# A change to a kernel

A Trainium2 kernel in Tile for eight cores. Each change is traced through the code before it is run; then its result is given, and at the end why.

## The inputs

From the reference program:

~~~python
D_MODEL = 1024
BATCH = 1
SEQ = 2048
DEPTH = 1
HEAD_DIM = D_MODEL // 16
A_HEADS = 4
IDX_HEADS = 4
IDX_DIM = HEAD_DIM
TOPK_MAX = 256
B_HEADS = 4
DIFF_DH = HEAD_DIM // 2
C_HEADS = 8
C_CONFIGS = ((128, 1), (512, 4), (2048, 16))
C_BLOCK = 128
Q_BLOCK = 128
MIX_WIDTH = (A_HEADS + B_HEADS + C_HEADS) * HEAD_DIM
FF_DIM = -(-8 * D_MODEL // (3 * 256)) * 256
DEEPNORM_ALPHA = (2 * DEPTH) ** 0.25
DEEPNORM_BETA = (8 * DEPTH) ** -0.25
LN_EPS = 1e-5
IN_SIZES = (A_HEADS * HEAD_DIM, HEAD_DIM, HEAD_DIM,
            IDX_HEADS * IDX_DIM, IDX_DIM, IDX_HEADS,
            B_HEADS * 2 * DIFF_DH, B_HEADS * 2 * DIFF_DH, B_HEADS * HEAD_DIM,
            C_HEADS * HEAD_DIM, C_HEADS * HEAD_DIM, C_HEADS * HEAD_DIM)
IN_COLS = sum(IN_SIZES)
kernel_name = 'hybrid_dsa_diff_dilated_deepnorm'
_first_inputs = setup_float32
_narrow_inputs = setup_float32
~~~

The reference program's inputs, by name, type and shape, before any split over the cores:

~~~text
x: bfloat16 [1, 2048, 1024]
w_in: bfloat16 [1, 1024, 3012]
w_o: bfloat16 [1, 1024, 1024]
lam: bfloat16 [1, 4, 32]
subln_g: bfloat16 [1, 64]
ln1_g: bfloat16 [1, 1024]
ln1_b: bfloat16 [1, 1024]
w_gate: bfloat16 [1, 1024, 2816]
w_up: bfloat16 [1, 1024, 2816]
w_down: bfloat16 [1, 2816, 1024]
ln2_g: bfloat16 [1, 1024]
ln2_b: bfloat16 [1, 1024]
~~~

## The kernel

This version passes the check below. Parts that the changes do not touch are left out, as marked.

~~~python
import numpy as np
import ml_dtypes
from concourse import mybir
import concourse.bass as bass
from concourse.libnrt import PhysicalAddress
from concourse.replica_groups import get_dma_mask_from_physical, logical_to_physical_core_id
from concourse.kernels.custom_comms.mesh import tile_mesh_alltoall_device, tile_mesh_allgather_device
BF = mybir.dt.bfloat16
F32 = mybir.dt.float32
F16 = mybir.dt.float16
A = mybir.AluOpType
ACT = mybir.ActivationFunctionType
GROUPS = [list(range(8))]
NEG = -1e30
N_BISECT = 14
ALPHA = 2.0 ** 0.25
LN_EPS = 1e-5
LAMBDA_INIT = 0.8 - 0.6
def input_shard_spec():
    return {}
def _tables():
    bf = ml_dtypes.bfloat16
# ... lines 23 to 28 left out
    def qa(slope, tt):
        h, l = tt - tt % 128, tt % 128
        o = np.zeros((5,) + tt.shape)
        o[0], o[1], o[2], o[3] = slope, slope, -slope * h, -slope * l
        return o
# ... lines 34 to 36 left out
    qA = np.stack([np.stack([qa(8.0 * 2.0 ** (-2.0 * (h + 1)), own + r) for h in range(4)], axis=1) for r in range(8)])
# ... lines 38 to 54 left out
class _Arena:
    def __init__(self, pool, limit, sfx):
        self.pool, self.limit, self.items, self.sfx = pool, limit, [], sfx
    def add(self, name, shape, dtype, start, end, bufs=1):
        n = int(np.prod(shape[1:])) * mybir.dt.size(dtype)
        self.items.append([name, shape, dtype, start, end, bufs, -(-n // 32) * 32 * bufs])
    def place(self):
        rng = np.random.RandomState(0)
        best = None
        for trial in range(200):
            jit = rng.uniform(0.6, 1.4, len(self.items)) if trial else np.ones(len(self.items))
            order = sorted(range(len(self.items)), key=lambda i: (-(self.items[i][4] - self.items[i][3] >= 9), -self.items[i][6] * jit[i]))
            placed, out, top = [], {}, 0
            for i in order:
                name, shape, dtype, s, e, bufs, n = self.items[i]
                off = 0
                for o, m, s2, e2 in sorted(placed):
                    if s <= e2 and s2 <= e and off < o + m:
                        if off + n <= o:
                            break
                        off = o + m
                placed.append((off, n, s, e))
                top = max(top, off + n)
                out[name] = (shape, dtype, bufs, off)
            if best is None or top < best[0]:
                best = (top, out)
            if top <= self.limit:
                break
        assert best[0] <= self.limit, (best[0], self.limit)
        self.where = best[1]
    def tile(self, name):
        shape, dtype, bufs, off = self.where[name]
        return self.pool.tile(list(shape), dtype, name=name + self.sfx, tag=name + self.sfx, bufs=bufs, offset=off)
def kernel(tc, ins, outs):
# ... lines 89 to 92 left out
    def after(dma, inst):
        tc.add_manual_dep(dma.ins, inst.ins.name, dep, reason="pace")
# ... lines 95 to 102 left out
    ps = es.enter_context(tc.tile_pool(name="psum", bufs=1, space=bass.MemoryType.PSUM))
    sb = es.enter_context(tc.tile_pool(name="sb", bufs=1))
    cst = es.enter_context(tc.tile_pool(name="cst", bufs=1, side="right"))
    def mm_tile(name, shape=(128, 1024), dtype=F32):
        return ps.tile(list(shape), dtype, name=name, tag="mm", bufs=2)
    def acc_tile(name, shape=(128, 512), dtype=F32):
        return ps.tile(list(shape), dtype, name=name, tag="acc", bufs=4)
    LOAD, PROJ, VPREP, CATT, BATT, A0, BAT2, A1, OP1, FFN, END = range(11)
    def plan(slow):
        ar = _Arena(sb, 206 * 1024, "z" if slow else "")
        for name, shape, dtype, s, e, s2, e2 in (
# ... lines 114 to 136 left out
            ("gt1", (128, 2048), BF, BATT, A1, VPREP, VPREP), ("cum1", (128, 2048), F16, BATT, A1, VPREP, VPREP), ("le1", (128, 2048), BF, BATT, A1, VPREP, VPREP),
            ("maskT", (128, 16, 256), BF, BATT, A1, VPREP, A1),
            ("src40", (128, 8, 2, 64), BF, CATT, BAT2, CATT, A1), ("src41", (128, 8, 2, 64), BF, CATT, A1, CATT, A1),
            ("recv40", (128, 8, 128), BF, A0, BAT2, CATT, A1), ("recv41", (128, 8, 128), BF, BAT2, A1, CATT, A1),
# ... lines 141 to 149 left out
            ("P", (128, 1024), BF, PROJ, A1, PROJ, A1),
            ("yo", (128, 1024), BF, END, END, END, END), ("yf", (128, 1024), F32, END, END, END, END),
            *((f"every{i}", (128, 8, 256 if i % 3 == 0 else 384), BF, FFN, END, FFN, END) for i in range(6)),
            *((f"w_o{i}", (128, 4, 1024), BF, PROJ, OP1, VPREP, OP1) for i in range(2)),
            *((f"w{k}{g}", (128, 8, 512 if g < 5 else 256), BF, (CATT, CATT, BATT, BATT, OP1, FFN)[g], END, FFN, END) for g in range(6) for k in "gu"),
            *((f"wd{g}", (128, 4 if g < 5 else 2, 1024), BF, FFN, END, FFN, END) for g in range(6)),
        ):
            if slow:
                s, e = s2, e2
            if s is not None:
                ar.add(name, shape, dtype, s, e, {"P": 3, "yo": 2, "yf": 2}.get(name, 1))
        ar.place()
        return ar.tile
    ENG = mybir.EngineType
    man = tc.manual_schedule(engines={ENG.DVE, ENG.PE, ENG.Activation, ENG.SP, ENG.Pool})
    pid = nc.sync.partition_id()
    def run(slow):
        T_ = plan(slow)
        small = T_("small")
        used = [0]
        def sm(n):
            used[0] += n
            return small[:, used[0] - n:used[0]]
        masks = T_("masks")
        ident = masks[:, 0:128]
        m1 = masks[:, 128:384].rearrange("p (r i) -> p r i", r=8)
        m4 = masks[:, 384:640].rearrange("p (r i) -> p r i", r=2)
# ... lines 177 to 179 left out
        wCk = [T_("wCk0"), T_("wCk1")]
        nc.scalar.dma_start(out=ident, in_=masks_d[:, 0:128])
        x_own = x.rearrange("(i r) d -> r i d", r=8)
        for T in range(2):
# ... lines 184 to 187 left out
        qT_C, qT_B, kT_B, qA, kA = (T_(k) for k in ("qT_C", "qT_B", "kT_B", "qA", "kA"))
        kT_C = [T_(f"kT_C{z}") for z in range(3)]
        maskI = T_("maskI")
        lam = cst.tile([128, 4, 32], BF, name="lam")
        subg = cst.tile([128, 64], BF, name="subg")
# ... lines 193 to 198 left out
            def ld(o, i):
                after(nc.sync.dma_start(out=o, in_=i), inst)
# ... lines 201 to 218 left out
        ones = cst.tile([128, 1], BF, name="ones")
        nc.gpsimd.memset(ones[:], 1.0)
        VC, VB, VA = T_("VC"), T_("VB"), T_("VA")
# ... lines 222 to 225 left out
        vcp, scp = nc.vector.tensor_copy, nc.scalar.copy
        for T in range(2):
# ... lines 228 to 232 left out
        def proj(ps_ap, lhs):
            for c in range(8):
                nc.tensor.matmul(ps_ap, lhsT=lhs(c), rhs=xT[:, c, :], start=(c == 0), stop=(c == 7))
# ... lines 236 to 240 left out
        vcp(out=kvsrc[:, 0:256], in_=p0[:, 0:256])
# ... lines 242 to 249 left out
        scp(out=qiT[:].rearrange("p a b -> p (a b)"), in_=p1[:])
        wi = sm(8)
        p1w = acc_tile("p1w")
        for T in range(2):
# ... lines 254 to 256 left out
        vcp(out=wi, in_=p1w[:, 0:8])
# ... lines 258 to 262 left out
        def pair(w, o0, name):
            pg = acc_tile(name)
            for u in range(2):
                proj(pg[:, 256 * u:256 * u + 256], lambda c: w[:, c, o0 + 128 * u:o0 + 128 * u + 128])
            return pg[:].rearrange("p (j i) -> p j i", j=2)
        def proj_c(z, g):
            pgv = pair(wCk[z], 256 * g, "pg")
            for a in range(2):
                scp(out=src1[64 * z:64 * z + 64, 4 * g + a:4 * g + a + 3:2, :], in_=pgv[64 * a:64 * a + 64])
# ... lines 272 to 276 left out
        src2, src3, recv2, recv3 = (T_(k) for k in ("src2", "src3", "recv2", "recv3"))
# ... lines 278 to 280 left out
        vt1, vt4, vtb, vAt = (T_(k) for k in ("vt1", "vt4", "vtb", "vAt"))
        pcp = nc.gpsimd.tensor_copy
# ... lines 283 to 304 left out
            def fin():
                if mc >= 0:
                    nc.tensor.matmul(sp[:], lhsT=ident, rhs=maskI[:, 512 * mc:512 * mc + 512], start=False, stop=True, skip_group_check=True)
                scp(out=sc[T][:, 512 * ch:512 * ch + 512], in_=sp[:])
            return fin
        def proj_v(g):
            pgv = pair(wCv, 256 * g, "pgv")
            for a in range(2):
                scp(out=src2[0:64, 4 * g + a:4 * g + a + 3:2, :], in_=pgv[64 * a:64 * a + 64])
# ... lines 314 to 318 left out
        def proj_vb():
            pgv = pair(wB, 512, "pgb")
            for a in range(2):
                for m in range(2):
                    if m == 0:
                        scp(out=src3v[:, :, a, 0, :], in_=pgv[64 * a:64 * a + 64])
                    else:
                        pcp(out=src3v[:, :, a, 1, :], in_=src3v[:, :, a, 0, :])
            tile_mesh_alltoall_device(tc, recv3[:], src3[:], replica_groups=GROUPS)
        def proj_qa():
            p2v = pair(wA1, 0, "p2")
            for a in range(2):
                scp(out=qA[0:64, a::2, :], in_=p2v[64 * a:64 * a + 64])
        PAIRS = 6
        class Search:
            def __init__(self, T):
                self.T, self.k, self.ready = T, 0, False
                self.sh, self.sel = T_(f"sh{T}"), T_(f"sel{T}")
                self.cand, self.cnt, self.g = sm(1), sm(N_BISECT), sm(1)
            def init(self):
                T = self.T
# ... lines 340 to 346 left out
            def count(self):
                nc.vector.tensor_scalar(out=self.sel[:], in0=self.sh[:], scalar1=self.cand, scalar2=None, op0=A.is_ge, op1=A.add, accum_out=self.cnt[:, self.k:self.k + 1])
            def good(self):
                nc.vector.tensor_scalar(out=self.g, in0=self.cnt[:, self.k:self.k + 1], scalar1=256.0, scalar2=2.0 ** -self.k, op0=A.is_ge, op1=A.mult)
            def move(self):
                nc.vector.scalar_tensor_tensor(out=self.cand, in0=self.g, scalar=2.0 ** -(self.k + 1), in1=self.cand, op0=A.subtract, op1=A.add)
                self.k += 1
# ... lines 354 to 368 left out
        pairs = [PAIRS]
        def fill(n=1):
            for _ in range(n):
                todo = [se for se in (s0, s1) if se.k < N_BISECT and se.ready]
                if s0.k == N_BISECT:
                    s0.k += 1
                    s0.tail()
                    continue
                if len(todo) == 2:
                    if pairs[0] > 0:
                        pairs[0] -= 1
                    else:
                        todo = todo[:1]
                if todo:
                    for f in ("count", "good", "move"):
                        for se in todo:
                            getattr(se, f)()
                elif s1.k == N_BISECT:
                    s1.k += 1
                    s1.tail()
        def order1(dst, src, eng=vcp):
            eng(out=dst.rearrange("p (n r i) -> p n r i", n=16, r=8), in_=src.rearrange("p r (n i) -> p n r i", n=16))
        def order4(dst, src):
            d = dst.rearrange("p (o b z i) -> p o b z i", o=4, b=4, z=2)
            sv = src.rearrange("p (z o) (b i) -> p o b z i", z=2, b=4)
            for o in range(4):
                vcp(out=d[:, o], in_=sv[:, o])
        vcp(out=kiT[:].rearrange("p (i r) -> p i r", r=8), in_=kvall[:, :, 0:256].rearrange("p r i -> p i r"))
        s0, s1 = Search(0), Search(1)
        k1 = recv1[64:128]
        fin = None
        for it, (T, ch) in enumerate(((0, 0), (0, 1), (1, 0), (1, 1), (1, 2), (1, 3))):
            rls = index_qk(T, ch)
            if fin is not None:
                fin()
            if it < 2:
# ... lines 405 to 407 left out
            elif it < 4:
                proj_v(it - 2)
            else:
                proj_qk(it - 4)
            if it == 2:
                s0.init()
            if it >= 2:
                fill()
            fin = index_sum(T, ch, rls)
            if it == 3:
                vcp(out=qT_C[0:64], in_=recv1[0:64])
                order1(kT_C[0][0:64], k1)
            if it == 4:
                order4(kT_C[1][0:64], k1)
                vcp(out=kT_C[2][0:64], in_=k1.rearrange("p r i -> p (r i)"))
        def blk_keys(t, rows, kind, b):
            if kind < 2:
                return t[rows, 128 * b:128 * b + 128]
            R, par = b // 2, b % 2
            return t[rows, 256 * R + par:256 * R + 256:2]
        def vprep(dst, base, srct, rows, kind, engs, tile=acc_tile, halves=(0, 1)):
            for half in halves:
                pt = tile("vt", (128, 8, 64), BF)
                for b in range(8):
                    ap = blk_keys(srct, rows, kind, 8 * half + b)
                    nc.tensor.matmul(pt[:, b, :], lhsT=ap, rhs=ident[rows, rows], is_transpose=True, start=True, stop=True)
                engs[half](out=dst[:, base + 8 * half:base + 8 * half + 8, 0:64], in_=pt[:])
        def prep_vc():
            order1(vt1[:], recv2[0:64])
            order4(vt4[:], recv2[0:64])
            vprep(VC, 0, vt1, slice(0, 64), 0, (scp, vcp))
            vprep(VC, 16, vt4, slice(0, 64), 1, (scp, vcp))
            vprep(VC, 32, recv2[:].rearrange("p r i -> p (r i)"), slice(0, 64), 2, (scp, vcp))
            order1(vtb[:], recv3[:], pcp)
            pcp(out=vAt[64:128].rearrange("p (i r) -> p i r", r=8), in_=kvall[64:128, :, 256:512].rearrange("p r i -> p i r"))
            pcp(out=kA[0:64].rearrange("p (i r) -> p i r", r=8), in_=kvall[0:64, :, 256:512].rearrange("p r i -> p i r"))
        def prep_b():
            for g in range(2):
                vcp(out=qT_B[64 * g:64 * g + 32], in_=recv2[64:96, 4 * g:4 * g + 4])
                order1(kT_B[64 * g:64 * g + 32], recv2[96:128])
        def late_vprep(k):
            if k < 2:
                vprep(VB, 0, vtb, slice(0, 64), 0, (scp, scp), mm_tile, (k,))
            else:
                vprep(VA, 0, vAt, slice(64, 128), 0, (scp, scp), mm_tile, (k - 2,))
        w_o = [T_(f"w_o{i}") for i in range(2)]
        w3 = {"g": wg3, "u": wu3}
        wgu = {}
        def wgu_loads(g):
            out = []
            for k in "gu":
                t = wgu[k, g] = T_(f"w{k}{g}")
                out.append((t[:], w3[k][:, :, 512 * g:min(2816, 512 * g + 512)]))
            return out
        for i in range(2):
            nc.sync.dma_start(out=w_o[i][:], in_=wo3[:, 4 * i:4 * i + 4])
        loads = [] if slow else wgu_loads(0) + wgu_loads(1) + wgu_loads(2) + wgu_loads(3)
        def pace(inst, q):
            if q and inst is not None:
                o, i_ = q.pop(0)
                after(nc.sync.dma_start(out=o, in_=i_), inst)
        r69 = slice(0, 128)
        GROUPS_C = [[(0, 4 * g + u) for u in range(4)] for g in range(4)] + [[(1, 4 * g + u) for u in range(4)] for g in range(4)]
        GROUPS_C += [[(2, 8 * g + u) for u in range(8)] for g in range(2)]
        def c_qk(items):
            mm = mm_tile("cqk")
            off, spans = 0, []
            for kind, b in items:
                if kind == 0:
                    w = 32 if b < 15 else 16
                    sl = (slice(None), slice(16 * b, 16 * b + w))
                    mk, n, r = m1[:, :, 0:w], 8 * w, 8
                elif kind == 1:
                    o, bb = b // 4, b % 4
                    w = 128 if bb < 3 else 64
                    sl = (slice(o, None, 4), slice(64 * bb, 64 * bb + w))
                    mk, n, r = m4[:, :, 0:w], 2 * w, 2
                else:
                    sl = (b // 2, slice(b % 2, None, 2))
                    mk, n, r = m16, 128, 1
                o_ap = mm[:, off:off + n]
                if r > 1:
                    o_ap = o_ap.rearrange("p (r i) -> p r i", r=r)
                nc.tensor.matmul(o_ap, lhsT=blk_keys(kT_C[kind], r69, kind, b), rhs=qT_C[(r69,) + sl], start=True, stop=False)
                nc.tensor.matmul(o_ap, lhsT=ident, rhs=mk, start=False, stop=True)
                spans.append((kind, b, off, n, sl, o_ap))
                off += n
            return mm, off, spans
        def c_exp(mm, off):
            P = T_("P")
            return P, nc.scalar.activation(out=P[:, 0:off], in_=mm[:, 0:off], func=ACT.Exp, scale=0.125)
        def c_pv(ucv, P, spans):
            for kind, b, o0, n, sl, o_ap in spans:
                Pv = P[:, o0:o0 + n]
                if kind == 0:
                    w = n // 8
                    Pv = Pv.rearrange("p (r i) -> p r i", r=8)
                    for c in range(4):
                        nc.tensor.matmul(ucv[c][:, :, 16 * b:16 * b + w], lhsT=VC[:, b, 0:65], rhs=Pv[:, c::4, :],
                                         start=(b == 0), stop=False, skip_group_check=True)
                elif kind == 1:
                    o, bb = b // 4, b % 4
                    w = n // 2
                    nc.tensor.matmul(ucv[o][:, :, 64 * bb:64 * bb + w], lhsT=VC[:, 16 + b, 0:65],
                                     rhs=Pv.rearrange("p (r i) -> p r i", r=2), start=False, stop=False, skip_group_check=True)
                else:
                    R, par = b // 2, b % 2
                    nc.tensor.matmul(ucv[R % 4][:, R // 4, par::2], lhsT=VC[:, 32 + b, 0:65], rhs=Pv,
                                     start=False, stop=(R >= 4 and par == 1), skip_group_check=True)
        def c_acc():
            return [acc_tile(f"uc{c}")[0:65].rearrange("p (r i) -> p r i", r=2) for c in range(4)]
        def c_evac(ucv):
            for c in range(4):
                (scp if c % 2 else vcp)(out=W["UC"][0:65, c::4, :], in_=ucv[c])
        def c_finish():
            for T in range(2):
                pt = acc_tile("ut", (128, 8, 66), BF)
                for R in range(8):
                    nc.tensor.transpose(out=pt[:, R, 0:65], in_=W["UC"][0:65, R, 128 * T:128 * T + 128], identity=ident[0:65, 0:65])
                nc.vector.reciprocal(out=rcC[:, T, :], in_=pt[:, :, 64])
                nc.vector.tensor_tensor(out=W[f"src4{T}"][:, :, 0, :], in0=pt[:, :, 0:64],
                                        in1=rcC[:, T, :].unsqueeze(2).to_broadcast([128, 8, 64]), op=A.mult)
        B_ITEMS = [(c2, n) for c2 in range(2) for n in range(8 * c2 + 8)]
        def b_qk(c2, n):
            off = max(0, 16 * n - 128 * c2)
            mm = mm_tile("bqk", (128, 8, 128))
            for g in range(2):
                rows = slice(64 * g, 64 * g + 64)
                nc.tensor.matmul(mm[:, 4 * g:4 * g + 4, off:128], lhsT=blk_keys(kT_B, rows, 0, n),
                                 rhs=qT_B[rows, :, 128 * c2 + off:128 * c2 + 128], start=True, stop=True)
            if n >= 8 * c2:
                for g in range(2):
                    nc.tensor.matmul(mm[:, 4 * g:4 * g + 4, off:off + 16], lhsT=ident, rhs=m1[:, 4 * g:4 * g + 4, 0:16],
                                     start=False, stop=True, skip_group_check=True)
            return mm, off
        def b_exp(mm, off):
            P = T_("P")
            Pv = P[:].rearrange("p (r i) -> p r i", r=8)
            if off:
                nc.gpsimd.memset(Pv[:, :, 0:off], 0.0)
            return Pv, nc.scalar.activation(out=Pv[:, :, off:128], in_=mm[:, :, off:128], func=ACT.Exp)
        def b_pv(ub, Pv, c2, n):
            for R in range(8):
                nc.tensor.matmul(ub[R // 4][:, R % 4, 0:65], lhsT=Pv[:, R, :], rhs=VB[:, n, 0:65],
                                 start=(n == 0 and R % 4 == 0), stop=(n == 8 * c2 + 7), skip_group_check=True)
        def b_acc():
            return [acc_tile(f"ub{g}", (128, 4, 128)) for g in range(2)]
        def b_finish(ub, c2):
            for g in range(2):
                nc.vector.reciprocal(out=rcB[:, c2, 4 * g:4 * g + 4], in_=ub[g][:, :, 64])
                nc.vector.tensor_tensor(out=W[f"src4{c2}"][:, 4 * g:4 * g + 4, 1, :], in0=ub[g][:, :, 0:64],
                                        in1=rcB[:, c2, 4 * g:4 * g + 4].unsqueeze(2).to_broadcast([128, 4, 64]), op=A.mult)
        def slow_cb():
            MT = T_("MTc")
# ... lines 562 to 569 left out
            for c2, n in B_ITEMS:
                mm, off = b_qk(c2, n)
                v = mt8[:, :, 128 * c2 + off:128 * c2 + 128]
                nc.vector.tensor_tensor(out=v, in0=v, in1=mm[:, :, off:128], op=A.max)
            write_max(MT, 16, lambda j: qT_B[64 * (j // 8) + 36:64 * (j // 8) + 37, (j // 2) % 4, 128 * (j % 2):128 * (j % 2) + 128])
            fresh("UC", "src40", "src41")
            ucv = c_acc()
            for items in GROUPS_C:
                mm, off, spans = c_qk(items)
                c_pv(ucv, c_exp(mm, off)[0], spans)
            c_evac(ucv)
            c_finish()
            for c2 in range(2):
                ub = b_acc()
                for n in range(8 * c2 + 8):
                    b_pv(ub, b_exp(*b_qk(c2, n))[0], c2, n)
                b_finish(ub, c2)
        def a_qk(T, n):
            off = max(0, 16 * n - 128 * T)
            mm = acc_tile("aqk", (128, 4, 128))
            nc.tensor.matmul(mm[:, :, off:128], lhsT=blk_keys(kA, r69, 0, n), rhs=qA[r69, :, 128 * T + off:128 * T + 128], start=True, stop=False)
            nc.tensor.matmul(mm[:, :, off:128], lhsT=ident, rhs=masks_T[0][:, n, 128 * T + off:128 * T + 128].unsqueeze(1).to_broadcast([128, 4, 128 - off]),
                             start=False, stop=True)
            return mm, off
        def a_exp(S, off):
            pre = off and W["PA"] is not None
            Pv = (W["PA"][:, off // 16] if pre else T_("P")[:, 0:512]).rearrange("p (h i) -> p h i", h=4)
            if off and not pre:
                nc.gpsimd.memset(Pv[:, :, 0:off], 0.0)
            nc.scalar.activation(out=Pv[:, :, off:128], in_=S[:, :, off:128], func=ACT.Exp, scale=0.125)
            return Pv
        def a_pv(ua, Pv, T, n):
            for h in range(4):
                nc.tensor.matmul(ua[:, h, 0:65], lhsT=Pv[:, h, :], rhs=VA[:, n, 0:65],
                                 start=(n == 0 and h == 0), stop=(n == 8 * T + 7), skip_group_check=True)
        def a_finish(ua, T):
            nc.vector.reciprocal(out=rcA[:, T], in_=ua[:, :, 64])
            nc.vector.tensor_tensor(out=W["mixn"][:, T, 0], in0=ua[:, :, 0:64], in1=rcA[:, T].unsqueeze(2).to_broadcast([128, 4, 64]), op=A.mult)
        def a_pass(T, started=(), hook=lambda n: None):
            ua = acc_tile("ua", (128, 4, 128))
            nkb, q = 8 * T + 8, list(started)
            for n in range(nkb):
                while len(q) < 2 and n + len(q) < nkb:
                    q.append(a_qk(T, n + len(q)))
                Pv = a_exp(*q.pop(0))
                if n + 1 + len(q) < nkb:
                    q.append(a_qk(T, n + 1 + len(q)))
                a_pv(ua, Pv, T, n)
                hook(n)
            a_finish(ua, T)
        def slow_a(T):
            MT = T_("MTa")
            mt = MT[:, 0:512].rearrange("p (h i) -> p h i", h=4)
            nc.vector.memset(MT[:, 0:512], -3e38)
            for n in range(8 * T + 8):
                mm, off = a_qk(T, n)
                v = mt[:, :, off:128]
                nc.vector.tensor_tensor(out=v, in0=v, in1=mm[:, :, off:128], op=A.max)
            write_max(MT, 4, lambda j: qA[68:69, j, 128 * T:128 * T + 128])
            ua = acc_tile("ua", (128, 4, 128))
            for n in range(8 * T + 8):
                a_pv(ua, a_exp(*a_qk(T, n)), T, n)
            a_finish(ua, T)
        def flag_count():
            rcs = [rcC.rearrange("p t r -> p (t r)"), rcB.rearrange("p t r -> p (t r)"), rcA.rearrange("p t h -> p (t h)")]
            good = sm(6)
            jk = cst.tile([128, 16], F32, name="jk")
            for j, rc in enumerate(rcs):
                n = rc.free_size()
                nc.vector.tensor_scalar(out=jk[:, 0:n], in0=rc, scalar1=1e-25, scalar2=None, op0=A.is_ge, op1=A.add, accum_out=good[:, 2 * j:2 * j + 1])
                nc.vector.tensor_scalar(out=jk[:, 0:n], in0=rc, scalar1=1e25, scalar2=None, op0=A.is_le, op1=A.add, accum_out=good[:, 2 * j + 1:2 * j + 2])
            gsum = sm(1)
            nc.vector.tensor_reduce(out=gsum, in_=good, axis=mybir.AxisListType.X, op=A.add)
            fl, fr = cst.tile([128, 2], BF, name="fl"), cst.tile([128, 8, 2], BF, name="fr")
            vcp(out=fl[:], in_=gsum.to_broadcast([128, 2]))
            tile_mesh_allgather_device(tc, fr[:], fl[:], "R p f -> S p R f", replica_groups=GROUPS)
            return fr
        def flag_sum(fr):
            fsum, fb = sm(1), cst.tile([128, 1], BF, name="fb")
            nc.vector.tensor_reduce(out=fsum, in_=fr[:].rearrange("p r f -> p (r f)"), axis=mybir.AxisListType.X, op=A.add)
            nc.vector.tensor_scalar(out=fb[:], in0=fsum, scalar1=16.0 * 80, scalar2=None, op0=A.is_lt)
            fp = acc_tile("flp")
            nc.tensor.matmul(fp[0:1, 0:1], lhsT=ones[:], rhs=fb[:], start=True, stop=True)
            fi = cst.tile([1, 1], mybir.dt.int32, name="fi")
            nc.vector.tensor_scalar(out=fi[:], in0=fp[0:1, 0:1], scalar1=0.5, scalar2=None, op0=A.is_ge)
            return fi
        def write_max(mt, nt, row_of):
            neg = cst.tile([128, 16], BF, name="neg", tag="neg")
            mx = cst.tile([128, 16], F32, name="mx", tag="mx")
            for t0 in range(0, nt, 8):
                k = min(8, nt - t0)
                pt = acc_tile("mxp", (128, 8, 128), BF)
                for b in range(k):
                    nc.tensor.transpose(out=pt[:, b, :], in_=mt[:, 128 * (t0 + b):128 * (t0 + b) + 128], identity=ident)
                nc.vector.tensor_reduce(out=mx[:, t0:t0 + k], in_=pt[:, 0:k, :], axis=mybir.AxisListType.X, op=A.max)
            nc.vector.tensor_scalar(out=neg[:, 0:nt], in0=mx[:, 0:nt], scalar1=-1.0, scalar2=None, op0=A.mult)
            pr = acc_tile("mxr", (128, 128), BF)
            nc.tensor.transpose(out=pr[0:nt, :], in_=neg[:, 0:nt], identity=ident)
            mr = cst.tile([16, 128], BF, name="mr", tag="mr")
            vcp(out=mr[0:nt], in_=pr[0:nt, :])
            for j in range(nt):
                nc.sync.dma_start(out=row_of(j), in_=mr[j:j + 1, :])
        W = {}
        def fresh(*names):
            for k in names:
                W[k] = T_(k)
        rcC = sm(16).rearrange("p (t r) -> p t r", t=2)
        rcB = sm(16).rearrange("p (t r) -> p t r", t=2)
        rcA = sm(8).rearrange("p (t h) -> p t h", t=2)
        masks_T = []
        def put_mask(T, se):
            if not masks_T:
                masks_T.append(T_("maskT"))
            maskT = masks_T[0]
            for n0 in range(0, 8 * T + 8, 8):
                pt = mm_tile("mt", (128, 8, 128))
                for b in range(8):
                    for j, t in enumerate((se.sel, se.gt)):
                        nc.tensor.matmul(pt[:, b, :], lhsT=t[:, 128 * (n0 + b):128 * (n0 + b) + 128], rhs=ident, start=(j == 0), stop=(j == 1))
                nc.scalar.activation(out=maskT[:, n0:n0 + 8, 128 * T:128 * T + 128], in_=pt[:], func=ACT.Copy, scale=1e30, bias=-2e30)
        lp = cst.tile([128, 2, 32], F32, name="lp")
        ls, nlam = sm(2), sm(1)
        ms, rs = sm(8), sm(8)
        def lam_full():
            nc.vector.tensor_tensor(out=lp[:], in0=lam[:, 0::2, :], in1=lam[:, 1::2, :], op=A.mult)
            nc.vector.tensor_reduce(out=ls, in_=lp[:], axis=mybir.AxisListType.X, op=A.add)
            nc.scalar.activation(out=ls, in_=ls, func=ACT.Exp)
            nc.vector.tensor_tensor(out=nlam, in0=ls[:, 1:2], in1=ls[:, 0:1], op=A.subtract)
            nc.vector.tensor_scalar(out=nlam, in0=nlam, scalar1=-LAMBDA_INIT, scalar2=None, op0=A.add)
        def a2a(T):
            tile_mesh_alltoall_device(tc, W[f"recv4{T}"][:], W[f"src4{T}"][:].rearrange("p s w d -> p s (w d)"), replica_groups=GROUPS)
        def combine(T):
            h4 = slice(4 * T, 4 * T + 4)
            r4 = W[f"recv4{T}"][:].rearrange("p s (w d) -> p s w d", w=2)
            ob, sq = W["ob"], W["sq"]
            vcp(out=W["mixc"][:, T], in_=r4[:, :, 0, :])
            nc.vector.scalar_tensor_tensor(out=ob[:], in0=r4[:, 1::2, 1, :], scalar=nlam, in1=r4[:, 0::2, 1, :], op0=A.mult, op1=A.add)
            nc.vector.tensor_tensor(out=sq[:], in0=ob[:], in1=ob[:], op=A.mult)
            nc.vector.tensor_reduce(out=ms[:, h4], in_=sq[:], axis=mybir.AxisListType.X, op=A.add)
            nc.vector.tensor_scalar(out=ms[:, h4], in0=ms[:, h4], scalar1=1.0 / 64, scalar2=LN_EPS, op0=A.mult, op1=A.add)
            nc.gpsimd.tensor_tensor(out=rs[:, h4], in0=ms[:, h4], in1=mhalf[:, 0:4], op=A.pow)
            nc.vector.tensor_tensor(out=ob[:], in0=ob[:], in1=sg.unsqueeze(1).to_broadcast([128, 4, 64]), op=A.mult)
            nc.vector.tensor_tensor(out=W["mixn"][:, T, 1], in0=ob[:], in1=rs[:, h4].unsqueeze(2).to_broadcast([128, 4, 64]), op=A.mult)
        sg = cst.tile([128, 64], F32, name="sg")[:]
        def mix_T(T, eng):
            pt = acc_tile("mxt", (128, 8, 128), BF)
            for c in range(8):
# ... lines 717 to 723 left out
        def load_ln(i):
            for k in (f"ln{i}_g", f"ln{i}_b"):
                lnp[k] = T_(k)
                nc.sync.dma_start(out=lnp[k][:], in_=ins[k][0].unsqueeze(0).to_broadcast([128, 1024]))
        hs = [slice(512 * hf, 512 * hf + 512) for hf in range(2)]
        lnst = [cst.tile([128, 24], F32, name=f"lnst{j}") for j in range(4)]
        def ln_in(j, y, hf, src, res):
            nc.vector.scalar_tensor_tensor(out=y[:, hs[hf]], in0=res[:, hs[hf]], scalar=ALPHA, in1=src, op0=A.mult, op1=A.add)
            nc.vector.bn_stats(out=lnst[j][:, 6 * hf:6 * hf + 6], in_=y[:, hs[hf]])
# ... lines 733 to 743 left out
        def wo_ln(T, hf, y):
# ... lines 745 to 747 left out
            ln_in(T, y, hf, mo[:], xn[:, T, :])
        def ln1_T(T):
            for hf in range(2):
                pt = acc_tile("x1t", (128, 4, 128), BF)
                for c in range(4):
                    nc.tensor.transpose(out=pt[:, c, :], in_=x1s[0][:, T, 512 * hf + 128 * c:512 * hf + 128 * c + 128], identity=ident)
                scp(out=x1s[1][:, 4 * hf:4 * hf + 4, 128 * T:128 * T + 128], in_=pt[:])
        hT = [None, None]
        def gate_up(T, g):
            nf = min(4, 22 - 4 * g)
            pgt, put = acc_tile("pgt"), acc_tile("put")
            for pt, w in ((pgt, wgu["g", g]), (put, wgu["u", g])):
                for u in range(nf):
                    for c in range(8):
                        nc.tensor.matmul(pt[:, 128 * u:128 * u + 128], lhsT=w[:, c, 128 * u:128 * u + 128],
                                         rhs=x1s[1][:, c, 128 * T:128 * T + 128], start=(c == 0), stop=(c == 7))
            hv = hT[T][:, 4 * g:4 * g + nf, :].rearrange("p a b -> p (a b)")
            nc.scalar.activation(out=hv, in_=pgt[:, 0:128 * nf], func=ACT.Silu)
            nc.vector.tensor_tensor(out=hv, in0=hv, in1=put[:, 0:128 * nf], op=A.mult)
        def zero_pa():
            for n in range(1, 8):
                nc.gpsimd.memset(W["PA"][:, n].bitcast(F32), 0.0)
        def down(T, dn):
            for d, c in zip(dn, DN):
                for f in range(22):
                    nc.tensor.matmul(d[:], lhsT=hT[T][:, f, :], rhs=wd[f // 4][:, f % 4, c], start=(f == 0), stop=(f == 21))
        DN = (slice(0, 512), slice(512, 768), slice(768, 1024))
        CUT = (slice(0, 256), slice(256, 640), slice(640, 1024))
        def dn_tiles():
            return [acc_tile("dn", (128, c.stop - c.start)) for c in DN]
        every, wd = [], []
        def load_down():
            hT[1] = T_("hT1")
            if hT[0] is None:
                hT[0] = T_("hT0")
            for i in range(6):
                wd.append(T_(f"wd{i}"))
                nc.sync.dma_start(out=wd[i][:], in_=wd3[:, 4 * i:min(22, 4 * i + 4)])
            load_ln(2)
            for i in range(6):
                every.append(T_(f"every{i}"))
                nc.gpsimd.memset(every[i][:].rearrange("p r f -> p (r f)").bitcast(F32), 0.0)
        def finish(T, dn, whole=False):
            yo, yf = T_("yo"), T_("yf")
            o = outs[0][0, 1024 * T:1024 * T + 1024].rearrange("(p r) d -> p r d", r=8)
            ev = every[3 * T:3 * T + 3]
            lst = lnst[2 + T]
            mv, ve, rstd = lst[:, 18:20], lst[:, 20:21], lst[:, 21:22]
            g, b = lnp["ln2_g"], lnp["ln2_b"]
            with tc.collective(replica_groups=GROUPS, shared_outs=[e[:] for e in ev], sems=3, stream=f"out{T}") as cc:
                for k, (d, c) in enumerate(zip(dn, DN)):
                    nc.vector.scalar_tensor_tensor(out=yf[:, c], in0=x1s[0][:, T, c], scalar=ALPHA, in1=d[:], op0=A.mult, op1=A.add)
                    nc.vector.bn_stats(out=lst[:, 6 * k:6 * k + 6], in_=yf[:, c])
                nc.vector.bn_aggr(out=mv, in_=lst[:, 0:18])
                nc.vector.tensor_scalar(out=ve, in0=mv[:, 1:2], scalar1=LN_EPS, scalar2=None, op0=A.add)
                nc.gpsimd.tensor_tensor(out=rstd, in0=ve, in1=mhalf[:, 0:1], op=A.pow)
                for c in CUT:
                    nc.vector.scalar_tensor_tensor(out=yf[:, c], in0=yf[:, c], scalar=mv[:, 0:1], in1=g[:, c], op0=A.subtract, op1=A.mult)
                    nc.vector.scalar_tensor_tensor(out=yo[:, c], in0=yf[:, c], scalar=rstd, in1=b[:, c], op0=A.mult, op1=A.add)
                if whole:
                    for c, e, sem in zip(CUT, ev, cc.sems):
                        inc = cc.remote_dma_broadcast_einops(e[:], yo[:, c], remote_sem=sem, repeat="R p f -> S p R f")
                        cc.wait_inc(sem, inc, acquire=[e[:]])
                for arm in () if whole else tc.SwitchCoreId([ENG.Pool], n=512):
                    rank = arm.logical % 8
                    root = PhysicalAddress.from_phys(logical_to_physical_core_id(arm.logical - rank, arm.node_id_4), arm.node_id_4)
                    mask = get_dma_mask_from_physical(arm.pa.phys, root.phys)
                    for c, e, sem in zip(CUT, ev, cc.sems):
                        cc.remote_dma(e[:, rank, :], yo[:, c], remote_sem=sem, pid=root.pnc, routing_id=root.rid, dma_engine_mask=mask)
                    if rank == 0:
                        chip = arm.pa.phys - arm.pa.phys % 8
                        got = sum(get_dma_mask_from_physical(chip + k, root.phys).bit_count() for k in range(8))
                        for e, sem in zip(ev, cc.sems):
                            cc.wait_inc(sem, got, acquire=[e[:]])
            for c, e in zip(CUT, ev):
                nc.sync.dma_start(out=o[:, :, c], in_=e[:])
        def slow_rest():
            tile_mesh_alltoall_device(tc, recv2[:], src2[:], replica_groups=GROUPS)
            fin()
            s1.init()
            proj_vb()
            proj_qa()
            prep_vc()
            prep_b()
            for k in range(4):
                late_vprep(k)
            while s1.k <= N_BISECT:
                fill()
            for T, se in enumerate((s0, s1)):
                put_mask(T, se)
            W["PA"] = None
            slow_cb()
            fresh("recv40", "recv41")
            for T in range(2):
                a2a(T)
            lam_full()
            nc.vector.tensor_scalar(out=sg, in0=subg[:], scalar1=1.0 - LAMBDA_INIT, scalar2=None, op0=A.mult)
            fresh("mixn", "mixc", "mixT", "ob", "sq")
            for T in range(2):
                slow_a(T)
                combine(T)
                mix_T(T, scp)
            load_ln(1)
            for T in range(2):
                if T == 0:
                    x1s.extend((T_("x1"), T_("x1T")))
                y = T_("ya" if T == 0 else "yb")
                for hf in range(2):
                    wo_ln(T, hf, y)
# ... lines 857 to 872 left out
        fin()
        q0 = c_qk(GROUPS_C[0])
        s1.init()
        P0 = c_exp(*q0[:2])
        qk = c_qk(GROUPS_C[1])
        proj_vb()
        proj_qa()
        P1 = c_exp(*qk[:2])
        fill()
        prep_vc()
        fresh("UC", "src40", "src41")
        exps = [P0, P1]
        spans = [q0[2], qk[2]]
        ucv = c_acc()
        for g in range(10):
            if g >= 2:
                exps.append(c_exp(*qk[:2]))
                spans.append(qk[2])
            P, e = exps[g]
            pace(e, loads)
            if g >= 1:
                qk = c_qk(GROUPS_C[g + 1]) if g < 9 else b_qk(0, 0)
            c_pv(ucv, P, spans[g])
            if 5 <= g < 9:
                late_vprep(g - 5)
            if g == 3:
                prep_b()
            else:
                fill()
        c_evac(ucv)
        fresh("PA")
        zero_pa()
        ub = b_acc()
        for n in range(8):
            Pv, e = b_exp(*qk)
            if n < 7:
                qk = b_qk(0, n + 1)
            b_pv(ub, Pv, 0, n)
            if n == 2:
                c_finish()
            if s0.k <= N_BISECT or n % 2 == 1:
                fill()
            if n == 6:
                while s0.k <= N_BISECT:
                    fill()
                put_mask(0, s0)
        b_finish(ub, 0)
        fresh("mixn", "recv40")
        a2a(0)
        lam_full()
        nc.vector.tensor_scalar(out=sg, in0=subg[:], scalar1=1.0 - LAMBDA_INIT, scalar2=None, op0=A.mult)
        nxt_b = []
        def during_a0(n):
            if n == 6:
                nxt_b.append(b_qk(1, 0))
            if n == 0:
                fill()
        a_pass(0, hook=during_a0)
        load_ln(1)
        fresh("recv41", "mixc", "mixT", "ob", "sq")
        ya = T_("ya")
        x1s.extend((T_("x1"), T_("x1T")))
        qk = nxt_b[0]
        ub = b_acc()
        for n in range(16):
            Pv, e = b_exp(*qk)
            if n < 15:
                qk = b_qk(1, n + 1)
            b_pv(ub, Pv, 1, n)
            if n == 0:
                combine(0)
            elif n == 4:
                mix_T(0, scp)
                mo = [acc_tile("mo"), acc_tile("mo")]
            elif 5 <= n < 13:
                c = n - 5
                for hf in range(2):
                    nc.tensor.matmul(mo[hf][:], lhsT=W["mixT"][:, c, 0:128], rhs=w_o[c // 4][:, c % 4, hs[hf]], start=(c == 0), stop=(c == 7))
            if n > 0:
                fill()
        for hf in range(2):
            ln_in(0, ya, hf, mo[hf][:], xn[:, 0, :])
        b_finish(ub, 1)
        a2a(1)
        ln_out(0, ya, 1, x1s[0][:, 0, :])
        hT[0] = T_("hT0")
        NG1 = 0
        while s1.k <= N_BISECT:
            fill()
        put_mask(1, s1)
        a_pass(1, hook=lambda n: combine(1) if n == 0 else None)
        ln1_T(0)
        fr = flag_count()
        mix_T(1, scp)
        for o, i_ in wgu_loads(4):
            nc.sync.dma_start(out=o, in_=i_)
        gate_up(0, NG1)
        yb = T_("yb")
        wo_ln(1, 0, yb)
        wo_ln(1, 1, yb)
        ln_out(1, yb, 1, x1s[0][:, 1, :])
        for o, i_ in wgu_loads(5):
            nc.sync.dma_start(out=o, in_=i_)
        load_down()
        for g in range(NG1 + 1, 6):
            gate_up(0, g)
        fi = flag_sum(fr)
        ln1_T(1)
        for g in range(2):
            gate_up(1, g)
        dn0 = dn_tiles()
        down(0, dn0)
        finish(0, dn0)
        for g in range(2, 6):
            gate_up(1, g)
        dn1 = dn_tiles()
        down(1, dn1)
        finish(1, dn1)
        return fi
    fi = run(False)
    bad = nc.values_load(fi[:], min_val=0, max_val=1)
    with tc.If(bad != 0):
        run(True)
    man.__exit__(None, None, None)
    es.close()
~~~

## The check

Each version is built for the chip and then run in the instruction-level simulator with its race detector on. The run must end, and the outputs must be finite and agree with the reference within bounds. A version can fail by a data race, a semaphore race, a deadlock, NaN or inf, wrong values, a read of memory that it has not written, or a refusal by the build. The simulator fills memory that was never written with NaN and refuses most reads of bytes that still belong to an earlier tile. Tile gives a tile its slot at its first write; tiles of one tag take their slots in the order in which the code first writes them, while other ready work may be reordered; a deadlock over slots is found when the kernel is built.

## Change 1, to the kernel above

~~~diff
--- before.py
+++ after.py
@@ -157,7 +157,7 @@
             if slow:
                 s, e = s2, e2
             if s is not None:
-                ar.add(name, shape, dtype, s, e, {"P": 3, "yo": 2, "yf": 2}.get(name, 1))
+                ar.add(name, shape, dtype, s, e, {"P": 4, "yo": 2, "yf": 2}.get(name, 1))
         ar.place()
         return ar.tile
     ENG = mybir.EngineType
@@ -419,7 +419,7 @@
                 order1(kT_C[0][0:64], k1)
             if it == 4:
                 order4(kT_C[1][0:64], k1)
-                vcp(out=kT_C[2][0:64], in_=k1.rearrange("p r i -> p (r i)"))
+                nc.gpsimd.tensor_copy(out=kT_C[2][0:64], in_=k1.rearrange("p r i -> p (r i)"))
         def blk_keys(t, rows, kind, b):
             if kind < 2:
                 return t[rows, 128 * b:128 * b + 128]
@@ -432,6 +432,10 @@
                     ap = blk_keys(srct, rows, kind, 8 * half + b)
                     nc.tensor.matmul(pt[:, b, :], lhsT=ap, rhs=ident[rows, rows], is_transpose=True, start=True, stop=True)
                 engs[half](out=dst[:, base + 8 * half:base + 8 * half + 8, 0:64], in_=pt[:])
+        def prep_b():
+            for g in range(2):
+                pcp(out=qT_B[64 * g:64 * g + 32], in_=recv2[64:96, 4 * g:4 * g + 4])
+                order1(kT_B[64 * g:64 * g + 32], recv2[96:128], pcp)
         def prep_vc():
             order1(vt1[:], recv2[0:64])
             order4(vt4[:], recv2[0:64])
@@ -439,17 +443,21 @@
             vprep(VC, 16, vt4, slice(0, 64), 1, (scp, vcp))
             vprep(VC, 32, recv2[:].rearrange("p r i -> p (r i)"), slice(0, 64), 2, (scp, vcp))
             order1(vtb[:], recv3[:], pcp)
+            prep_b()
             pcp(out=vAt[64:128].rearrange("p (i r) -> p i r", r=8), in_=kvall[64:128, :, 256:512].rearrange("p r i -> p i r"))
             pcp(out=kA[0:64].rearrange("p (i r) -> p i r", r=8), in_=kvall[0:64, :, 256:512].rearrange("p r i -> p i r"))
-        def prep_b():
-            for g in range(2):
-                vcp(out=qT_B[64 * g:64 * g + 32], in_=recv2[64:96, 4 * g:4 * g + 4])
-                order1(kT_B[64 * g:64 * g + 32], recv2[96:128])
         def late_vprep(k):
-            if k < 2:
-                vprep(VB, 0, vtb, slice(0, 64), 0, (scp, scp), mm_tile, (k,))
-            else:
-                vprep(VA, 0, vAt, slice(64, 128), 0, (scp, scp), mm_tile, (k - 2,))
+            vprep(VB if k < 2 else VA, 0, vtb if k < 2 else vAt, slice(0, 64) if k < 2 else slice(64, 128), 0, (scp, scp), mm_tile, (k % 2,))
+        def spare_vprep(pt, dst, srct, rows, blocks, eng):
+            for i, b in enumerate(blocks):
+                nc.tensor.matmul(pt[:, i, :], lhsT=blk_keys(srct, rows, 0, b), rhs=ident[rows, rows], is_transpose=True, start=True, stop=True,
+                                 skip_group_check=True)
+            eng(out=dst[:, blocks[0]:blocks[-1] + 1, 0:64], in_=pt)
+        def spare_c(mm, g):
+            pt = mm[:, 896:1024].bitcast(BF).rearrange("p (b d) -> p b d", b=4)
+            spare_vprep(pt, VB, vtb, slice(0, 64), range(4 * g, 4 * g + 4), vcp if g % 2 else scp)
+        def spare_b(mm, h):
+            spare_vprep(mm[:, :, 0:32].bitcast(BF), VA, vAt, slice(64, 128), range(8 * h, 8 * h + 8), vcp if h else scp)
         w_o = [T_(f"w_o{i}") for i in range(2)]
         w3 = {"g": wg3, "u": wu3}
         wgu = {}
@@ -467,8 +475,8 @@
                 o, i_ = q.pop(0)
                 after(nc.sync.dma_start(out=o, in_=i_), inst)
         r69 = slice(0, 128)
-        GROUPS_C = [[(0, 4 * g + u) for u in range(4)] for g in range(4)] + [[(1, 4 * g + u) for u in range(4)] for g in range(4)]
-        GROUPS_C += [[(2, 8 * g + u) for u in range(8)] for g in range(2)]
+        GROUPS_C = [[(0, 4 * g + u) for u in range(4)] for g in range(4)] + [[(2, 8 * g + u) for u in range(8)] for g in range(2)]
+        GROUPS_C += [[(1, 4 * g + u) for u in range(4)] for g in range(4)]
         def c_qk(items):
             mm = mm_tile("cqk")
             off, spans = 0, []
@@ -509,11 +517,11 @@
                     o, bb = b // 4, b % 4
                     w = n // 2
                     nc.tensor.matmul(ucv[o][:, :, 64 * bb:64 * bb + w], lhsT=VC[:, 16 + b, 0:65],
-                                     rhs=Pv.rearrange("p (r i) -> p r i", r=2), start=False, stop=False, skip_group_check=True)
+                                     rhs=Pv.rearrange("p (r i) -> p r i", r=2), start=False, stop=(bb == 3), skip_group_check=True)
                 else:
                     R, par = b // 2, b % 2
                     nc.tensor.matmul(ucv[R % 4][:, R // 4, par::2], lhsT=VC[:, 32 + b, 0:65], rhs=Pv,
-                                     start=False, stop=(R >= 4 and par == 1), skip_group_check=True)
+                                     start=False, stop=False, skip_group_check=True)
         def c_acc():
             return [acc_tile(f"uc{c}")[0:65].rearrange("p (r i) -> p r i", r=2) for c in range(4)]
         def c_evac(ucv):
@@ -587,16 +595,20 @@
         def a_qk(T, n):
             off = max(0, 16 * n - 128 * T)
             mm = acc_tile("aqk", (128, 4, 128))
-            nc.tensor.matmul(mm[:, :, off:128], lhsT=blk_keys(kA, r69, 0, n), rhs=qA[r69, :, 128 * T + off:128 * T + 128], start=True, stop=False)
-            nc.tensor.matmul(mm[:, :, off:128], lhsT=ident, rhs=masks_T[0][:, n, 128 * T + off:128 * T + 128].unsqueeze(1).to_broadcast([128, 4, 128 - off]),
-                             start=False, stop=True)
+            nc.tensor.matmul(mm[:, :, off:128], lhsT=blk_keys(kA, r69, 0, n), rhs=qA[r69, :, 128 * T + off:128 * T + 128], start=True, stop=(T == 1 and not slow))
+            if slow or T == 0:
+                nc.tensor.matmul(mm[:, :, off:128], lhsT=ident, rhs=masks_T[0][:, n, 128 * T + off:128 * T + 128].unsqueeze(1).to_broadcast([128, 4, 128 - off]),
+                                 start=False, stop=True)
             return mm, off
-        def a_exp(S, off):
+        def a_exp(S, off, n):
             pre = off and W["PA"] is not None
             Pv = (W["PA"][:, off // 16] if pre else T_("P")[:, 0:512]).rearrange("p (h i) -> p h i", h=4)
             if off and not pre:
                 nc.gpsimd.memset(Pv[:, :, 0:off], 0.0)
             nc.scalar.activation(out=Pv[:, :, off:128], in_=S[:, :, off:128], func=ACT.Exp, scale=0.125)
+            if n is not None:
+                nc.vector.tensor_tensor(out=Pv[:, :, off:128], in0=Pv[:, :, off:128],
+                                        in1=masks_T[0][:, n, 128 + off:256].unsqueeze(1).to_broadcast([128, 4, 128 - off]), op=A.mult)
             return Pv
         def a_pv(ua, Pv, T, n):
             for h in range(4):
@@ -607,14 +619,15 @@
             nc.vector.tensor_tensor(out=W["mixn"][:, T, 0], in0=ua[:, :, 0:64], in1=rcA[:, T].unsqueeze(2).to_broadcast([128, 4, 64]), op=A.mult)
         def a_pass(T, started=(), hook=lambda n: None):
             ua = acc_tile("ua", (128, 4, 128))
-            nkb, q = 8 * T + 8, list(started)
+            nkb, q, ps_ = 8 * T + 8, list(started), []
             for n in range(nkb):
                 while len(q) < 2 and n + len(q) < nkb:
                     q.append(a_qk(T, n + len(q)))
-                Pv = a_exp(*q.pop(0))
-                if n + 1 + len(q) < nkb:
-                    q.append(a_qk(T, n + 1 + len(q)))
-                a_pv(ua, Pv, T, n)
+                while len(ps_) < 1 + T and n + len(ps_) < nkb:
+                    ps_.append(a_exp(*q.pop(0), n + len(ps_) if T else None))
+                    if n + len(ps_) + len(q) < nkb:
+                        q.append(a_qk(T, n + len(ps_) + len(q)))
+                a_pv(ua, ps_.pop(0), T, n)
                 hook(n)
             a_finish(ua, T)
         def slow_a(T):
@@ -628,7 +641,7 @@
             write_max(MT, 4, lambda j: qA[68:69, j, 128 * T:128 * T + 128])
             ua = acc_tile("ua", (128, 4, 128))
             for n in range(8 * T + 8):
-                a_pv(ua, a_exp(*a_qk(T, n)), T, n)
+                a_pv(ua, a_exp(*a_qk(T, n), None), T, n)
             a_finish(ua, T)
         def flag_count():
             rcs = [rcC.rearrange("p t r -> p (t r)"), rcB.rearrange("p t r -> p (t r)"), rcA.rearrange("p t h -> p (t h)")]
@@ -677,6 +690,8 @@
         rcB = sm(16).rearrange("p (t r) -> p t r", t=2)
         rcA = sm(8).rearrange("p (t h) -> p t h", t=2)
         masks_T = []
+        mone = sm(1)
+        nc.gpsimd.memset(mone, -1.0)
         def put_mask(T, se):
             if not masks_T:
                 masks_T.append(T_("maskT"))
@@ -686,7 +701,10 @@
                 for b in range(8):
                     for j, t in enumerate((se.sel, se.gt)):
                         nc.tensor.matmul(pt[:, b, :], lhsT=t[:, 128 * (n0 + b):128 * (n0 + b) + 128], rhs=ident, start=(j == 0), stop=(j == 1))
-                nc.scalar.activation(out=maskT[:, n0:n0 + 8, 128 * T:128 * T + 128], in_=pt[:], func=ACT.Copy, scale=1e30, bias=-2e30)
+                if T == 1 and not slow:
+                    nc.scalar.activation(out=maskT[:, n0:n0 + 8, 128:256], in_=pt[:], func=ACT.Relu, bias=mone)
+                else:
+                    nc.scalar.activation(out=maskT[:, n0:n0 + 8, 128 * T:128 * T + 128], in_=pt[:], func=ACT.Copy, scale=1e30, bias=-2e30)
         lp = cst.tile([128, 2, 32], F32, name="lp")
         ls, nlam = sm(2), sm(1)
         ms, rs = sm(8), sm(8)
@@ -828,7 +846,6 @@
             proj_vb()
             proj_qa()
             prep_vc()
-            prep_b()
             for k in range(4):
                 late_vprep(k)
             while s1.k <= N_BISECT:
@@ -893,12 +910,9 @@
             if g >= 1:
                 qk = c_qk(GROUPS_C[g + 1]) if g < 9 else b_qk(0, 0)
             c_pv(ucv, P, spans[g])
-            if 5 <= g < 9:
-                late_vprep(g - 5)
-            if g == 3:
-                prep_b()
-            else:
-                fill()
+            if g < 9 and g + 1 >= 6:
+                spare_c(qk[0], g - 5)
+            fill()
         c_evac(ucv)
         fresh("PA")
         zero_pa()
@@ -910,7 +924,9 @@
             b_pv(ub, Pv, 0, n)
             if n == 2:
                 c_finish()
-            if s0.k <= N_BISECT or n % 2 == 1:
+            if n < 7 and n + 1 in (2, 3):
+                spare_b(qk[0], n - 1)
+            if s0.k <= N_BISECT or n % 2 == 1 and n < 6:
                 fill()
             if n == 6:
                 while s0.k <= N_BISECT:
@@ -922,23 +938,27 @@
         lam_full()
         nc.vector.tensor_scalar(out=sg, in0=subg[:], scalar1=1.0 - LAMBDA_INIT, scalar2=None, op0=A.mult)
         nxt_b = []
+        b1 = []
         def during_a0(n):
-            if n == 6:
+            if n in (1, 4):
+                fill()
+            if n == 3:
                 nxt_b.append(b_qk(1, 0))
-            if n == 0:
-                fill()
+            if n == 5:
+                b1.append(b_exp(*nxt_b.pop(0)))
+                nxt_b.append(b_qk(1, 1))
         a_pass(0, hook=during_a0)
         load_ln(1)
         fresh("recv41", "mixc", "mixT", "ob", "sq")
         ya = T_("ya")
         x1s.extend((T_("x1"), T_("x1T")))
-        qk = nxt_b[0]
         ub = b_acc()
         for n in range(16):
-            Pv, e = b_exp(*qk)
             if n < 15:
-                qk = b_qk(1, n + 1)
-            b_pv(ub, Pv, 1, n)
+                b1.append(b_exp(*nxt_b.pop(0)))
+            if n < 14:
+                nxt_b.append(b_qk(1, n + 2))
+            b_pv(ub, b1.pop(0)[0], 1, n)
             if n == 0:
                 combine(0)
             elif n == 4:
@@ -975,11 +995,12 @@
             nc.sync.dma_start(out=o, in_=i_)
         load_down()
         for g in range(NG1 + 1, 6):
+            if g == 5:
+                ln1_T(1)
             gate_up(0, g)
-        fi = flag_sum(fr)
-        ln1_T(1)
         for g in range(2):
             gate_up(1, g)
+        fi = flag_sum(fr)
         dn0 = dn_tiles()
         down(0, dn0)
         finish(0, dn0)
~~~

### Trace

1. Hunks in order.
 - `P` goes from 3 to 4 buffers (+2048 B per partition).
 - The `kT_C[2]` copy moves to GpSimd.
 - `prep_b` moves to GpSimd, inside `prep_vc`.
 - `late_vprep` is folded to one line; new `spare_vprep`, `spare_c`, `spare_b` transpose into unused columns of mm tiles.
 - `GROUPS_C` puts kind 2 before kind 1, and the `stop` flags move.
 - `a_qk` drops the mask matmul for fast T=1; `a_exp` takes `n` and multiplies by a 0/1 mask.
 - `a_pass` gains the `ps_` queue; the slow caller passes None.
 - New `mone`; `put_mask(1)` uses Relu.
 - `slow_rest` and the C loop lose `prep_b`; the C, B0, A0 and B1 loops are repaced.
 - `ln1_T(1)` and `flag_sum` move.

2. Space and `small`. `P` grows by 2 KiB, and `small` is one column fuller. The sizes are in `plan`, partly left out, so neither total can be formed; the growth is small.

3. GpSimd operands. `kT_C[2][0:64]`, `qT_B`, `kT_B`, `recv1` and `recv2` are SBUF tiles, so the ban on GpSimd touching PSUM does not apply. Inputs start at partitions 64 and 96 and outputs at 0 and 64. The Trainium skill does not give a rule against differing start partitions for this copy. Does a Pool copy read bytes that another Q7 core wrote in the preceding Pool instruction? No: `recv1` and `recv2` come from the collectives, and Tile tracks the reads.

4. Order of `prep_b`. `recv2` is already read at the top of `prep_vc`. `qT_B` and `kT_B` are first used by `b_qk(0, 0)` at g=8→9, or in `slow_cb`; both follow `prep_vc`. The slow path calls `prep_vc`, so removing its own call loses nothing.

5. C groups. With the new order, g=0..3 are kind 0, 4 and 5 kind 2, 6..9 kind 1. Kind 2 fills 8·128 = 1024 columns. Kind 1 widths are 256+256+256+128 = 896. `spare_c(qk[0], g - 5)` runs for g=5..8, when qk holds groups 6..9, all kind 1. Columns 896:1024 are free: 128 fp32 are 256 bf16, 4 blocks of 64. Indices 0..3 cover VB blocks 0..15.

6. Does `start=True` in those transposes harm scores in the same bank? Columns 512:1024 share a bank. The Trainium skill's PSUM page says that the flag clears bits, not data, over the bank and the written quadrants. The score matmuls, `start=False, stop=True` included, precede the transposes on the in-order PE, and nothing accumulates there afterwards. The exp reads 0:896 in the next trip. ACT or DVE reading a bank that PE or the other engine uses is ordered by the same-bank tracking inside one tile.

7. Transpose form. Input and output are bf16, runs of 64 starting on a 4-byte boundary, so every pair is an aligned word. `ident[rows, rows]` matches rows 0:64 and 64:128.

8. `spare_b`. At n=1, qk is `b_qk(0, 2)` with off=32; at n=2, `b_qk(0, 3)` with off=48. `mm[:, :, 0:32]` is outside off:128 in both; as bf16 it is [128,8,64]. h = 0 and 1 cover VA blocks 0..7 and 8..15, before `a_pass(0)`. The exp reads only off:128. VB is complete at g=8, before the first `b_pv`.

9. Lifetimes. `vAt` is now last read in the B0 loop instead of in C. Could a tile placed over it be waited on early? `fresh("PA"); zero_pa()` runs on Pool before B0, and the `b_exp` memset at n=1 queues behind it; if `PA` overlapped `vAt`, a cycle through `b_pv` would be possible. The phases of `vAt` and `PA` are in the left-out part of `plan`, so this stays open and cannot carry the verdict.

10. Fill count. Four fills at it=2..5 advance s0 to 4 if s1 is not ready, one comes before the loop, and ten now run in C. Fills 5..10 use the six pairs, giving s0=10; 11..14 finish s0=14; the 15th, at g=9, calls `s0.tail()`. It formerly came at B0 n=0. All reads by the C loop's matmuls are already emitted at that point, since `c_pv(ucv, P, spans[g])` precedes `fill()`. `tail` is left out; its tiles' phases are not known.

11. Accumulation flags for C. `start=(b == 0)` of kind 0 still opens each of the four banks, and kinds 2 and 1 add. The last writes to `ucv[o]` are kind 1 with bb=3, now `stop`. `c_evac` follows. The sum is the same set of products.

12. Mask for T=1. The old form `1e30*pt - 2e30` gives 0 only for pt=2. Relu(pt-1) gives 1 for 2 and 0 for 1 and 0. `mone` is [128,1] fp32, written by Pool in `run` before `put_mask` reads it. `maskT` keys lie on partitions, as does Pv. The slice `128 + off:256` has 128-off columns, matching. In the slow path both halves use the additive form and `a_qk` adds it.

13. Can an unmasked exp overflow before the multiply? For T=1, off=16n-128 trims queries earlier than the block, so a future key is at most 127 tokens ahead. The steepest slope times 0.125 is 2^-2, adding about 32: exp near 1e14, finite in bf16 with ordinary scores. On a chip, overflow would turn `rcA` bad and trip the flag.

14. `a_pass(1)`. n=0: aqk 0,1; exp 0; aqk 2; exp 1; aqk 3; pv 0. Middle, n=7: ps_ holds 7, q holds 8,9; exp 8, aqk 10, pv 7. n=12: exp 13, aqk 15. n=13: exp 14, q=[15]. n=14: `len(q) < 2 and n + len(q) < nkb` is 15<16, so a second block 15 is computed; exp 15 takes the first copy. n=15: no exp, pv 15. The second copy is never read, writes its own acc tile, and `kA` and `qA` are written. It wastes two slots' time at most and holds nothing.

15. Slots there. First writes are aqk 0..3, then `ua`: four slots, and the fifth needs exp 0, which depends on no `ua`. For T=0, aqk 0,1,2 and `ua` fit in four. PA index off//16 is 1..7, once each per pass, and columns below off stay zero, as the multiply touches only off:128.

16. B1. At A0 n=3 `b_qk(1,0)`, at n=5 its exp and `b_qk(1,1)`. Trip 0: exp 1, qk 2, pv 0. Trip 7: exp 8, qk 9, pv 7. Trip 13: exp 14, qk 15, pv 13. Trip 14: exp 15, pv 14. Trip 15: pv 15. At most two mm tiles and two or three P tiles are alive, under 2 and 4.

17. Tail moves. `ln1_T(1)` at g=5 follows `ln_out(1, ...)` and precedes `gate_up(1, 0)`. `flag_sum(fr)` still precedes `return fi`; its one acc tile is released by the compare.

18. Weighing. Printed lines yield only a superfluous matmul. The riskiest new access is the transpose into live score tiles, closed by off ≥ 32 and 896 used columns with PE order. The remaining doubt is the arena phases of `vAt` and of the early `tail`, which would appear as a deadlock at build. The forecast is that the version passes.

Verdict before the run: it passes the check (chance of passing: 66 in 100).

### Result

The version failed with a data race.

~~~text
concourse.bass_interp.WorkerRaceCondition: Worker process crashed during simulation: 1 (exit code 1), 2 (exit code 1), 3 (exit code 1), 4 (exit code 1), 5 (exit code 1), 6 (exit code 1), 7 (exit code 1), 8 (exit code 1)
Worker 1 raised bass_rust.PsumBankConflict: PSUM bank conflict (core 0): PE WRITE(bqk_1091) and the earlier PE WRITE(bqk_1091) both use PSUM bank 4, partitions 0-31, and nothing orders them: the earlier instruction is PE instruction #1114 and engine PE is only synchronized with PE instructions through #1096. PSUM collision: two Tensor Engine matmuls from different row tiles (stationary operands at SBUF partitions 0 and 64, tiling mode 64x128) write the same PSUM bank quadrant (partitions 0-127 and 0-127) without ordering. The PE array runs different row tiles of one tiling mode concurrently; o [cut]
Prior Instruction I-1092 :  PE Matmult out=[dt.float32@bqk_1091_set+32:[[1024, 128], [128, 4], [1, 96]]] in=[dt.bfloat16@qT_B_124_set+32:[[1024, 64], [256, 4], [1, 96]], dt.bfloat16@kT_B_125_set+256:[[2048, 64], [1, 128]]] start_tensor_calc=True stop_tensor_calc=True tile_size=(64, 128) tile_position=(0, 0) ldweights=False  layer=timed_kernel
Current Instruction I-1104 :  PE Matmult out=[dt.bfloat16@bqk_1091_set:[[2048, 128], [1, 64]]] in=[dt.bfloat16@masks_108_set+49216:[[768, 64], [1, 64]], dt.bfloat16@vAt_328_set+131072:[[2048, 64], [1, 128]]] start_tensor_calc=True stop_tensor_calc=True is_transpose=True tile_size=(64, 128) tile_position=(64, 0) ldweights=False  layer=timed_kernel
Prior Instruction Traceback:
File "kernel.py", line 1013, in kernel
fi = run(False)
File "kernel.py", line 923, in run
qk = b_qk(0, n + 1)
File "kernel.py", line 544, in b_qk
nc.tensor.matmul(mm[:, 4 * g:4 * g + 4, off:128], lhsT=blk_keys(kT_B, rows, 0, n),
~~~

## Trying a fix

The message names two PE writes into one `bqk` tile, bank 4. The prior one, offset 32 with 96 columns, is the `g = 0` score matmul of `b_qk(0, 2)`: its `kT_B` rows start at partition 0, tile position (64 rows) 0. The current one is the change's `spare_b` transpose of `vAt`, rows 64:128, tile position 64. `mm[:, :, 0:32]` spans both banks, so blocks 0..3 enter the bank that row tile 0 wrote. Queue order does not order different row tiles of one tiling mode, and Tile adds nothing. `b_qk(0, 3)` repeats the slip. A repair must keep the transposes with writers of row tile 64: `mm[:, 4:8]`, the `g = 1` bank. It holds four blocks, so sixteen need four trips, n + 1 = 2..5. `spare_c` is safe: its scores use all 128 rows, another tiling mode.

~~~diff
--- before.py
+++ after.py
@@ -458,5 +458,5 @@
             spare_vprep(pt, VB, vtb, slice(0, 64), range(4 * g, 4 * g + 4), vcp if g % 2 else scp)
         def spare_b(mm, h):
-            spare_vprep(mm[:, :, 0:32].bitcast(BF), VA, vAt, slice(64, 128), range(8 * h, 8 * h + 8), vcp if h else scp)
+            spare_vprep(mm[:, 4:8, 0:32].bitcast(BF), VA, vAt, slice(64, 128), range(4 * h, 4 * h + 4), vcp if h % 2 else scp)
         w_o = [T_(f"w_o{i}") for i in range(2)]
         w3 = {"g": wg3, "u": wu3}
@@ -925,5 +925,5 @@
             if n == 2:
                 c_finish()
-            if n < 7 and n + 1 in (2, 3):
+            if n < 7 and n + 1 in (2, 3, 4, 5):
                 spare_b(qk[0], n - 1)
             if s0.k <= N_BISECT or n % 2 == 1 and n < 6:
~~~

Every `vAt` transpose now shares its bank only with scores of row tile 64 and full-height mask matmuls. Offsets 32, 48, 64 and 80 leave columns 0:32 free, and h = 0..3 covers VA blocks 0..15 before `a_pass(0)`. No space is added. `vAt` is read two trips longer, whose arena neighbours are not printed, and the early stop may have hidden a later fault in the repaced loops. Passing is likelier than not. Chance of passing: 72 in 100.

The patched version passed the check.

The run confirms that no unordered pair of row tiles remains on the executed paths and that outputs agree; the patched version was not run on a chip. The patch cures the fault, still uses spare columns, but spreads the VA transposes over four trips instead of two. "A repair must keep" is too strong: a PSUM tile of their own would also do. "Sixteen need four trips" holds only for `0:32`; from offset 64, eight blocks fit.

## Why change 1 failed

The deciding rule is in the message and on the Trainium skill's PSUM page: different row tiles of one tiling mode may not write one bank at the same time, and software must order them. Before the change, `vprep` wrote the VA transposes into an mm tile of their own, so only one row tile wrote there. In the failing version the g=1 score, two mask matmuls and eight matmuls of `b_pv` lie between the clashing pair; the checker does not count them as ordering. The PSUM page measured error 1004 or wrong sums for overlapping row tiles. Whether the ten full-array matmuls among those between prevent the overlap is not settled here; it was not run on a chip.

The trace in hindsight. Step 8 went wrong by carrying over the argument of step 6. Step 6's conclusion holds for `spare_c`, which the patched version leaves as it is. Step 8 checked only columns ("outside off:128 in both") and step 6 only `has_written` bits, queue order and the order of ACT and DVE against PE. PE against PE was closed by queue order, repeated in step 18 as "PE order". Step 18 is also wrong that the printed lines yield only a superfluous matmul: they yield this clash.

Step 7 even noted rows 64:128 for the transposes, without comparing them with the score matmuls' rows. `rows = slice(64 * g, 64 * g + 64)` beside `mm[:, 4 * g:4 * g + 4, off:128]`, 2 KiB per four blocks of 128 columns, shows the clash before any run.

The deadlock doubt in steps 9 and 10 named no certain fault; the patched version reads `vAt` even later in the B0 loop, and it passed.

To carry over. When matmuls or transposes are packed into spare columns of a live PSUM tile, compare the row tile (start partition and row count) of their stationary operand with that of every other matmul writing the same bank and quadrant, since the message faults different row tiles of one tiling mode that nothing orders. Disjoint columns and PE issue order do not cover different row tiles of one tiling mode; the same row tile or another bank does.
